# A change to a kernel

A Trainium2 kernel in raw Bass for eight cores. Each change is traced through the code before it is run; then its result is given, and at the end why.

## The inputs

From the reference program:

~~~python
D_MODEL = 1024
BATCH = 1
SEQ = 1024
DEPTH = 2
GRID_W = 64
CTX_LEN = 256
CONV_WIDTH = 512
CONV_K = 3
N_HEADS = 8
N_KV_HEADS = 2
GROUP = N_HEADS // N_KV_HEADS
HEAD_DIM = 64
ATTN_WIDTH = N_HEADS * HEAD_DIM
KV_WIDTH = N_KV_HEADS * HEAD_DIM
WINDOW = 128
BLOCK = 128
ROPE_THETA = 10000.0
ROPE_FREQS = HEAD_DIM // 4
EPS = 1e-6
NEG = -1e30
IN_COLS = 4 * CONV_WIDTH + 2 * ATTN_WIDTH + 2 * KV_WIDTH + 2 * D_MODEL
kernel_name = "hybrid_conv_swa_dit_block"
_drawn_inputs = setup_inputs
def setup_inputs(seed: int = 0) -> dict:
    key = jax.random.key(seed)
    ks = jax.random.split(key, 14)
    nrm = jax.random.normal
    f32 = jnp.float32
    return {
        "x": nrm(ks[0], (BATCH, SEQ, D_MODEL), f32),
        "c": nrm(ks[1], (BATCH, D_MODEL), f32),
        "ctx": nrm(ks[2], (BATCH, CTX_LEN, D_MODEL), f32),
        "c_ctx": nrm(ks[3], (D_MODEL,), f32),
        "norm_w": 1.0 + 0.02 * nrm(ks[4], (DEPTH, D_MODEL), f32),
        "w_mod": nrm(ks[5], (DEPTH, D_MODEL, 3 * D_MODEL), f32) * (0.5 * D_MODEL ** -0.5),
        "b_mod": 0.01 * nrm(ks[6], (DEPTH, 3 * D_MODEL), f32),
        "w_in": nrm(ks[7], (DEPTH, D_MODEL, IN_COLS), f32) * D_MODEL ** -0.5,
        "conv_w": nrm(ks[8], (DEPTH, CONV_K, CONV_WIDTH), f32) * CONV_K ** -0.5,
        "w_a_out": nrm(ks[9], (DEPTH, CONV_WIDTH, D_MODEL), f32) * CONV_WIDTH ** -0.5,
        "w_b_out": nrm(ks[10], (DEPTH, ATTN_WIDTH, D_MODEL), f32) * ATTN_WIDTH ** -0.5,
        "attn_sink": 0.5 * nrm(ks[11], (DEPTH, N_HEADS), f32),
        "w_o": nrm(ks[12], (DEPTH, D_MODEL, D_MODEL), f32) * D_MODEL ** -0.5,
        "final_norm_w": 1.0 + 0.02 * nrm(ks[13], (D_MODEL,), f32),
    }
def setup_inputs(seed=0):
    import zlib
    import numpy as np
    out = dict(_drawn_inputs(seed))
    spreads = {}
    factors = {'ctx': 5.613, 'norm_w': 7.302, 'b_mod': 6.476, 'attn_sink': 8.0, 'final_norm_w': 2.742}
    for name, (base, spread) in spreads.items():
        noise = np.random.default_rng([zlib.crc32(name.encode()), seed]).standard_normal(out[name].shape)
        drawn = base * np.exp(spread * noise) if base else spread * noise
        out[name] = __import__('jax').numpy.asarray(drawn.astype(out[name].dtype))
    for name, factor in factors.items():
        out[name] = (out[name] * factor).astype(out[name].dtype)
    return out
~~~

## The kernel

This version passes the check below. Parts that the changes do not touch are left out, as marked.

~~~python
import concourse.bass as bass
import numpy as np
from concourse import mybir
from contextlib import ExitStack
F32 = mybir.dt.float32
F32R = mybir.dt.float32r
BF16 = mybir.dt.bfloat16
ACT = mybir.ActivationFunctionType
ALU = mybir.AluOpType
AX = mybir.AxisListType
CORES = 8
D, SEQ, CTX, DEPTH, GRID_W = 1024, 1024, 256, 2, 64
CONV, CONV_K, HEADS, KV_HEADS, HD = 512, 3, 8, 2, 64
ATT, BLK, EPS, NEG = HEADS * HD, 128, 1e-6, -1e30
SCALE = HD ** -0.5
P = 128
KT = D // P
CT = CONV // P
PAIRS = HEADS // 2
BANK = 512
# ... lines 21 to 27 left out
WIN = 5 * BLK
LAT = 3 * BLK
MAIN = LAT + 2
OUTER = WIN - MAIN
HALF = OUTER // 2
STORE = MAIN + CTX
MIX = LAT + CTX
KEYS = WIN + CTX
CTX_BLK = WIN // BLK
OWN = 2 * BLK - HALF
V_C = 0
V_NW = V_C + 2 * KT
V_BM = V_NW + DEPTH * KT
V_CW = V_BM + DEPTH * 3 * KT
V_FN = V_CW + DEPTH * CONV_K * CT
# ... lines 43 to 45 left out
V_ALL = V_SEL + 2
RAW = 4
WS = 3
MORE = 2 * WS
BANKS = 4
EARLY = 2
XCHUNKS = 4
XK = KT // XCHUNKS
GROUPS, ROWS = 4, 32
CHUNK = KEYS // GROUPS
MID = 5
# ... lines 57 to 63 stand in the diff
        self.kind, self.layer, self.i, self.split = kind, layer, i, split
        self.parts = []
        self.raw = self.u = self.begins = self.ends = self.mod = None
    def ws(self):
        return self.u if self.u <= WS else (self.u - 1) % WS
# ... lines 69 to 72 left out
class Pair:
    def __init__(self, n, layer, tiles):
        self.n, self.layer, self.tiles = n, layer, tiles
        self.rows_after = self.sum_after = 0
    def early(self):
# ... lines 78 to 80 left out
        self.n, self.layer, self.pair, self.block = n, layer, pair, block
        lat = block < CTX_BLK
        self.keys = ([block - 1, block, block + 1] if lat else []) + [CTX_BLK, CTX_BLK + 1]
# ... lines 84 to 89 left out
        self.part = Part(2 * BLK)
class Plan:
    def __init__(self):
        self.items, self.tiles, self.pairs, self.steps = [], [], [], []
# ... lines 94 to 96 left out
    def new_tile(self, kind, layer, i, split=False):
# ... lines 98 to 106 left out
        if kind in "vk":
# ... lines 108 to 110 left out
        elif kind in ("wa", "wb"):
# ... lines 112 to 115 left out
        elif kind in ("wo", "wc"):
            spans = [(LAT, "h", 1, 0)] if kind == "wo" else [(CTX, "h", MAIN, LAT)]
        elif kind in ("C", "U"):
# ... lines 119 to 128 left out
    def build(self):
        it = self.items
        due = []
        for layer in range(DEPTH):
# ... lines 133 to 144 left out
            def fill(n):
                while n > 0 and (begun or todo):
                    if not begun:
                        kind, i = todo.pop(0)
                        begun.extend(self.tile(kind, layer, i))
                    slot = begun.pop(0)
                    if slot[1].kind == "Z" and not begun:
                        convolve()
                    it.append(slot)
                    if slot[1].kind == "U" and not begun:
                        conv.append(slot[1])
                    n -= 1 if slot[1].kind != "wa" or layer else 0.5
# ... lines 157 to 159 left out
            def modulate(n=1):
                for _ in range(n):
                    if not rows and firsts:
                        at, i = firsts.pop(0)
# ... lines 164 to 174 left out
            def queries(pair):
                slots = self.tile("q", layer, pair)
                return slots, [("stack", slots[0][1], n) for n in range(len(slots))]
            if layer == 0:
                k, v = self.tile("k", 0, 0), self.tile("v", 0, 0)
                slots, stacks = queries(0)
                keys = k[0][1]
                early = [self.pair(0, j, KT + j) for j in range(KT)]
                def rows_at(j):
                    return [("row", early[j], 0), ("row", early[j], 1)] if j < KT else []
                def summed(j):
                    return [("modsum", early[j]), ("modk", j), ("norm0", j)] if j < KT else []
# ... lines 187 to 205 stand in the diff
                v, k = self.tile("v", 1, 0), self.tile("k", 1, 0)
                qs = [queries(pair) for pair in range(3)]
                it += [wc[0], ("stat", 1, 0), wc[1], wc[2], ("rstd", 1, 0)]
                while due:
                    it.append(("modsum", due.pop(0)))
# ... lines 211 to 220 left out
                keys = k[0][1]
# ... lines 222 to 226 left out
            for pair in range(PAIRS):
                for block in blocks:
                    st = self.step(layer, pair, block)
                    it.append(("scores", st))
                    stacks = []
                    if layer and pair + 1 < PAIRS:
                        stacks = qs[pair + 1][1]
                    if layer == 0 and block == blocks[-1] and pair + 1 < PAIRS:
                        fill(len(begun))
                        slots, stacks = queries(pair + 1)
# ... lines 237 to 253 left out
            for i in range(KT // 2):
                for kind, j in (("gb", 2 * i), ("gb", 2 * i + 1)):
                    it += self.tile(kind, layer, j)
# ... lines 257 to 265 left out
            for j in range(KT):
                it += self.tile("wo", layer, j)
                if layer == 0:
                    modulate()
            if layer == 0:
# ... lines 271 to 277 stand in the diff
        for n, item in enumerate(self.items):
            if item[0] == "row":
                t = item[1].tiles[item[2]]
                t.mod, self.mods = self.mods, self.mods + 1
                t.begins = t.ends = n
# ... lines 283 to 291 left out
            if item[0] in ("slot", "av"):
# ... lines 293 to 299 left out
                else:
                    part.s, part.bank, part.turn = slots, ring % BANKS, ring // BANKS
                    slots, ring = slots + 1, ring + 1
            if item[0] == "slot":
                t, part = item[1], item[1].parts[item[2]]
                if t.kind in "kq" and (part.src == "o" or part.col != MAIN):
                    part.rope, ropes = ropes, ropes + 1
                if t.kind in ("Z", "zb"):
                    part.tanh, tanhs = tanhs, tanhs + 1
                    if item[2] == 0:
                        self.th_tiles.append(t)
# ... lines 311 to 329 stand in the diff
            self.low_after.setdefault(low, []).append(t)
            self.split_after.setdefault(after, []).append(t)
            t.begins = after
        self.tiles.sort(key=lambda t: t.begins)
        for n, t in enumerate(self.tiles):
            t.raw = n
        self.tables_after = max(t.raw for pair in self.pairs if pair.early() for t in pair.tiles)
        early = {t.raw for pair in self.pairs if pair.early() for t in pair.tiles}
        last_split = [[t for t in self.split if t.ws() == w][-1] for w in range(WS)]
# ... lines 339 to 354 stand in the diff
            if RAW <= t.slot < RAW + MORE and not before:
                self.raw_before[t.raw] = last_split[(t.slot - RAW) // 2]
# ... lines 357 to 362 stand in the diff
    def find(self, kind, layer, i):
        return next(t for t in self.tiles if (t.kind, t.layer, t.i) == (kind, layer, i))
def norm_parts(layer):
    if layer == 0:
        return [("x", 0, MAIN, 0), ("x", MAIN, CTX, MAIN), ("o", 0, OUTER, STORE)]
# ... lines 368 to 374 left out
def build(nc, plan, xs_in, xo_in, vec_in, cos_in, sin_in, mask_in, wt, out):
    stack = ExitStack()
    with stack:
        def sb(name, shape, dt=F32):
            return stack.enter_context(nc.sbuf_tensor(name, shape, dt))
# ... lines 380 to 387 left out
        ident, ident_b, ones = sb("ident", [P, P]), sb("ident_b", [P, P], BF16), sb("ones", [P, P])
        mask = sb("mask", [P, 6, BLK], BF16)
        cos_s, sin_s = sb("cos_s", [P, WIN]), sb("sin_s", [P, WIN])
        eps = sb("eps", [P, 1])
        vec = sb("vec", [P, V_ALL])
# ... lines 393 to 399 stand in the diff
        z0 = zone([("more", [P, MORE, KT * P], F32)], [("ws", [P, WS, 2, KT * P], F32R)])
        more, ws = z0["more"], z0["ws"]
        hS = sb("hS", [P, 2, KT, STORE], F32R)
        z6 = zone([("mid", [P, MID, KT * P], F32)],
                  [("kS", [P, 2, KV_HEADS, KEYS], F32R), ("v_all", [P, KEYS // BLK, KV_HEADS, P], F32R)])
        mid, kS, v_all = z6["mid"], z6["kS"], z6["v_all"]
        z5 = zone([("early", [P, EARLY, KT * P], F32)], [("szb", [P, PAIRS, MIX], F32)])
        early, szb = z5["early"], z5["szb"]
# ... lines 408 to 425 left out
        yS, xs, yf, h_own, x_own = (z1[n] for n in ("yS", "xs", "yf", "h_own", "x_own"))
        xo, vraw, k_raw, k_shuf, k_out, m = (z2[n] for n in ("xo", "vraw", "k_raw", "k_shuf", "k_out", "m"))
# ... lines 428 to 431 left out
        pp = stack.enter_context(nc.psum_tensor("pp", [P, BANKS, BANK], F32))
        pS = stack.enter_context(nc.psum_tensor("pS", [P, 3 * BANK], F32))
        pM = stack.enter_context(nc.psum_tensor("pM", [P, BANK], F32))
        def sem(name):
# ... lines 436 to 444 stand in the diff
        mm_done = sem("mm_done")
        slot_read = sems("slot_read", BANKS + 2)
# ... lines 447 to 454 stand in the diff
            sem(n) for n in ("rope_cos", "rope_shuf", "rope_sin", "rope_out", "st_hi", "st_lo"))
        v_turned, v_hi, v_lo = sem("v_turned"), sem("v_hi"), sem("v_lo")
        scores_done, mx_ready, negm_ready, sinkin_ready, exp_done, den_ready, rden_ready, p_ready = (
            sem(n) for n in ("scores_done", "mx_ready", "negm_ready", "sinkin_ready", "exp_done",
                             "den_ready", "rden_ready", "p_ready"))
        turn_done, pt_hi, pt_lo, half_ready, att_done = (
            sem(n) for n in ("turn_done", "pt_hi", "pt_lo", "half_ready", "att_done"))
        tanh_done, pads_zero, conv_step, y_hi, y_lo = (
            sem(n) for n in ("tanh_done", "pads_zero", "conv_step", "y_hi", "y_lo"))
        m_done, m_hi, x1_got, x_kept, xw_ready, out_ready, out_sent = (
            sem(n) for n in ("m_done", "m_hi", "x1_got", "x_kept", "xw_ready", "out_ready", "out_sent"))
# ... lines 466 to 470 left out
        def wait_summed(eng, part):
            eng.wait_ge(mm_done, part.s + 1)
# ... lines 473 to 480 left out
        def conv_cols(part, n):
            if n:
                return slice(part.pos, part.pos + part.w)
            at = part.pos and MAIN
# ... lines 485 to 499 left out
        def m_before(layer, d, n):
            return 2 * d + n if layer == 0 else 2 * KT + d
# ... lines 502 to 508 stand in the diff
            return 3 * k + part if layer == 0 else 3 * KT + part * KT + k
        def h_of(part):
            return hO if part.src == "o" else hS
        def squares(k):
# ... lines 513 to 520 stand in the diff
        def stat_before(layer):
            return sum(STATS[n] for n in range(layer))
        def raw_tile(t):
            if t.slot < RAW:
                return raw[:, t.slot]
# ... lines 526 to 537 left out
        def wait_split(eng, t):
            eng.wait_ge(w_lo[t.ws()], t.ws_turn())
# ... lines 540 to 553 left out
        x_av = {layer: [st for st in plan.steps if st.layer == layer][-1].part for layer in range(DEPTH)}
# ... lines 555 to 559 left out
        def rope_cols(t, part):
            at = MAIN if part.src == "o" else part.col
            return slice(at, at + part.w)
        def rope_places(t, part):
            if t.kind == "k":
                at = part.pos - CTX if part.src == "o" else part.pos
                places = [(k_raw, part.pos), (k_shuf, at), (k_out, at)]
            else:
                places = [(tensor, part.pos) for tensor in (q_raw, q_shuf, q_out)]
            if part.rope is None:
                places = places[:1]
            return [tensor[:, at:at + part.w] for tensor, at in places]
# ... lines 572 to 584 left out
        def runs(blocks):
            out_ = []
            for n, b in enumerate(blocks):
                if out_ and out_[-1][1] + out_[-1][2] == b:
                    out_[-1][2] += 1
                else:
                    out_.append([n, b, 1])
            return out_
        @block.sync
        def _(sp):
            def load(t):
# ... lines 596 to 605 stand in the diff
                k = slice(n * XK, (n + 1) * XK)
                sp.dma_start(xs[:, k], xs_in[:, k]).then_inc(x_got[n], 16)
                sp.dma_start(xo[:, k], xo_in[:, k]).then_inc(x_got[n], 16)
            for t in plan.tiles:
                load(t)
                if t.raw == plan.tables_after:
                    sp.dma_start(cos_s[:], cos_in).then_inc(tab_got, 16)
                    sp.dma_start(sin_s[:], sin_in).then_inc(tab_got, 16)
                    sp.dma_start(mask_f[:], mask_in).then_inc(tab_got, 16)
            for h in range(2):
                sp.wait_ge(out_ready, h + 1)
                k = slice(h * KT // 2, (h + 1) * KT // 2)
                sp.dma_start(out[:, k], h_own[:, k, 0:BLK]).then_inc(out_sent, 16)
            sp.wait_ge(out_sent, 32)
        @block.gpsimd
        def _(pool):
            for t, value in ((silu_p, 0.0), (ident, 0.0), (ident_b, 0.0), (ones, 1.0), (eps, EPS)):
                pool.memset(t[:], value).then_inc(const_ready, 1)
            pool.wait_ge(const_ready, 3)
            for mat in (ident, ident_b):
                pool.affine_select(out=mat[:], in_=mat[:], compare_op=ALU.not_equal, fill=1.0,
                                   base=0, pattern=[[-1, P]], channel_multiplier=1)\
                    .then_inc(const_ready, 1)
        @block.scalar
        def _(act):
            def split_after(n):
                for t in plan.split_after.get(n, []):
                    if t.ws_before() is not None:
                        wait_used(act, plan.split[t.ws_before()])
                    wait_raw(act, t)
# ... lines 636 to 642 stand in the diff
                wait_roped(t, part)
                if t.layer:
                    act.wait_ge(scores_done, steps_before(1, 0))
                    for before in plan.mid_last[:4]:
                        wait_raw_free(act, before)
                else:
                    wait_used(act, plan.split[WS])
# ... lines 650 to 664 left out
            def take_raw(t, part):
                wait_summed(act, part)
                if t.kind == "q" and q_before(t):
                    act.wait_ge(st_lo, q_before(t).parts[-1].stack + 1)
# ... lines 669 to 672 left out
            act.wait_ge(vec_got, 16)
            act.activation(silu_t[:], vec[:, V_C:V_C + 2 * KT], ACT.Tanh, scale=0.5).then_inc(silu_tanh, 1)
            act.preload_act_table(ACT.Sqrt)
            for at, item in enumerate(plan.items):
# ... lines 677 to 682 stand in the diff
                    act.activation(to[:, 0:STORE], xs[:, k, :], ACT.Square).then_inc(sq_ready, 1)
                    act.activation(to[:, STORE:KEYS], xo[:, k, :], ACT.Square).then_inc(sq_ready, 1)
                elif kind == "stat":
                    layer, n = item[1:]
                    a, w = stat_parts(1)[n] if layer else (0, CHUNK)
                    act.wait_ge(const_ready, 7)
                    act.wait_ge(sum_done, stat_before(layer) + n + 1)
                    act.activation(acc[:, a:a + w] if layer else grouped(), pS[:, n * BANK:n * BANK + w], ACT.Sqrt,
                                   bias=eps[:, 0:1], scale=1.0 / D).then_inc(rms_ready, 1)
                elif kind == "spread":
                    for h in range(2):
                        act.wait_ge(spread_done, h + 1)
                        act.activation(acc[:, 2 * h * CHUNK:2 * (h + 1) * CHUNK].rearrange("p (g t) -> p g t", g=2),
                                       pp[:, 2 * h:2 * h + 2, 0:CHUNK], ACT.Copy, scale=1.0 / ROWS)\
                            .then_inc(acc_ready, 1)
                elif kind == "table":
                    act.preload_act_table(ACT.Exp)
                elif kind == "own":
                    for k in range(KT):
                        act.wait_ge(own_t, k + 1)
                        act.activation(h_own[:, k, :], h_own[:, k, :], ACT.Identity,
                                       bias=modv[:, 1, k, 0:1]).then_inc(own_ready, 1)
                elif kind == "row":
                    pair, e = item[1:]
                    if e:
# ... lines 708 to 716 stand in the diff
                        act.wait_ge(xn_ready, norm_before(0, part, k) + 1)
                        act.activation((hS if name == "x" else hO)[:, 0, k, col:col + w], hf[:, part, 0:w],
# ... lines 719 to 725 stand in the diff
                        act.activation(x_own[:], x1[:, :, OWN:OWN + BLK], ACT.Copy).then_inc(x_kept, 1)
                    _, col, w, _ = norm_parts(layer)[part]
                    s = 1 if col == MAIN else 0
                    for k in range(k0, k1):
# ... lines 730 to 733 left out
                        act.activation(hS[:, 0, k, col:col + w], h, ACT.Identity, bias=shift)\
                            .then_inc(hh_ready, 1)
# ... lines 736 to 814 left out
                elif kind == "scores":
# ... lines 816 to 820 left out
                    for h in range(2):
                        act.activation(prob[:, h, 0:st.W], pS[:, h * st.W:(h + 1) * st.W], ACT.Exp,
                                       bias=negm[:, b, h:h + 1], scale=SCALE,
# ... lines 824 to 852 left out
                elif kind == "final":
                    act.wait_ge(sum_done, stat_before(2) + 1)
                    act.activation(acc[:, 0:BLK], pS[:, 0:BLK], ACT.Sqrt, bias=eps[:, 0:1], scale=1.0 / D)\
                        .then_inc(rms_ready, 1)
                split_after(at)
        @block.vector
        def _(dve):
            def rope(t, part):
                before, shuf, after = rope_places(t, part)
                dve.wait_ge(tab_got, 48)
                wait_read(dve, part)
                dve.tensor_tensor(after, before, cos_s[:, rope_cols(t, part)], ALU.mult).then_inc(rope_cos, 1)
# ... lines 865 to 877 stand in the diff
                    for a, b, n in key_cols(t, part):
                        for g in range(KV_HEADS):
                            own = slice(g * HD, (g + 1) * HD)
# ... lines 881 to 893 left out
            def low(t):
# ... lines 895 to 907 left out
            def lowered(layer, part, k, h):
                name, col, w, _ = norm_parts(layer)[part]
                s = 1 if col == MAIN else 0
                to = hS if name == "x" else hO
# ... lines 912 to 916 left out
            def convolve(t):
# ... lines 918 to 932 left out
                elif layer or i:
                    split = ya_before(CT if layer else i)
                    dve.wait_ge(y_lo, split)
                    dve.wait_ge(y_hi, split)
                w = BLK if layer else STORE
                for tap in range(CONV_K):
                    at = V_CW + (layer * CONV_K + tap) * CT + i
# ... lines 940 to 942 left out
                    else:
                        dve.scalar_tensor_tensor(out=cv[:, 0:w], in0=cu[:, tap:tap + w],
                                                 scalar=vec[:, at:at + 1], in1=cv[:, 0:w],
                                                 op0=ALU.mult, op1=ALU.add).then_inc(conv_step, 1)
                    dve.wait_ge(conv_step, conv_at(layer, i, tap + 2))
# ... lines 948 to 953 stand in the diff
                                     in0=silu_t[:].rearrange("p (s k) -> p s k", s=2), scalar=1.0,
                                     in1=vec[:, V_C:V_C + 2 * KT].rearrange("p (s k) -> p s k", s=2),
                                     op0=ALU.add, op1=ALU.mult).then_inc(silu_ready, 1)
# ... lines 957 to 978 stand in the diff
                            dve.wait_ge(hl_ready, norm_before(0, part, k - 1) + 1)
                        scaled(0, part, k, hf[:, part])
                        if k == part == 0:
                            low(plan.split[0])
                    lowered(0, 0, k, hf[:, 0])
                    if k:
                        dve.wait_ge(hl_ready, norm_before(0, 2, k - 1) + 1)
# ... lines 986 to 988 left out
                    if k == KT - 1:
                        dve.wait_ge(hl_ready, 3 * KT)
# ... lines 991 to 996 left out
                elif kind == "modv":
                    layer, t0, t1 = item[1:]
                    first = layer * 3 * KT + t0
# ... lines 1000 to 1007 left out
                    last.then_inc(modv_ready, 1)
                    dve.wait_ge(modv_ready, group)
                    if layer:
# ... lines 1011 to 1015 left out
                        last.then_inc(moda_ready, 1)
                    if item[3] == 3 * KT:
                        g = modv[:, layer, 2 * KT:3 * KT, 0:1 if layer else 2]
                        dve.tensor_scalar(g, g, 0.25, None, ALU.mult).then_inc(modg_ready, 1)
                elif kind == "rstd":
                    layer, n = item[1:]
# ... lines 1022 to 1028 stand in the diff
                        dve.scalar_tensor_tensor(out=h_own[:, k, :], in0=x1[:, k, c],
                                                 scalar=mod_a[:, 1, k, 0:1], in1=acc[:, c],
# ... lines 1031 to 1037 stand in the diff
                        if part * KT + k >= 4:
                            dve.wait_ge(hl_ready, n - 3)
                        scaled(layer, part, k, hf1[:, n % 4])
# ... lines 1041 to 1043 left out
                elif kind == "slot":
# ... lines 1045 to 1057 left out
                    elif t.kind in ("Z", "zb"):
# ... lines 1059 to 1063 left out
                        to = th[:, c] if t.kind == "Z" else szb[:, t.i, mix(part)]
# ... lines 1065 to 1072 left out
                    elif t.kind == "B":
# ... lines 1074 to 1076 left out
                        to = yf[:, t.i, :] if layer else cv[:, c]
# ... lines 1078 to 1200 left out
        def _(pe):
# ... lines 1202 to 1224 left out
            def project(t, n):
# ... lines 1226 to 1235 left out
                for k in range(kts):
# ... lines 1237 to 1239 left out
                    if t.split:
                        a = {"h": hS, "o": hO, "y": yS}[part.src]
                        hi, lo = halves(t, 0)[:, at:at + P], halves(t, 1)[:, at:at + P]
# ... lines 1243 to 1265 left out
            for item in plan.items:
# ... lines 1267 to 1280 left out
                elif kind == "modsum":
                    pair = item[1]
                    pe.wait_ge(rows_kept, pair.n + 1)
                    wait(pe, modv_ready, pair.sum_after)
                    for e, t in enumerate(pair.tiles):
                        at = 2 * (t.layer * 3 * KT + t.i)
                        last = pe.matmul(pM[:, at:at + 2], rows_s[:, e * P:(e + 1) * P], vec[:, V_SEL:V_SEL + 2],
                                         start=True, stop=True)
                    last.then_inc(mod_done, 1)
# ... lines 1290 to 1296 stand in the diff
                elif kind == "spread":
                    pe.wait_ge(rstd_ready, 1)
                    for g in range(GROUPS):
                        rows = slice(g * ROWS, (g + 1) * ROWS)
                        last = pe.matmul(pp[:, g, 0:CHUNK], ones[rows, :], grouped()[rows, :], start=True, stop=True)
                        if g % 2:
                            last.then_inc(spread_done, 1)
                elif kind == "first":
                    kind, k = item[1:]
# ... lines 1306 to 1320 stand in the diff
                    layer, n = item[1:]
                    a, w = stat_parts(layer)[n]
                    pe.wait_ge(sq_added, added_before(0, KT, n))
                    pe.wait_ge(pt_lo, next(st for st in plan.steps if st.layer == layer).rounds0)
                    pe.matmul(pS[:, n * BANK:n * BANK + w], ones[:], acc[:, a:a + w],
                              start=True, stop=True).then_inc(sum_done, 1)
# ... lines 1327 to 1329 left out
                elif kind == "vturn":
# ... lines 1331 to 1335 left out
                    for r in range(V_ROUNDS[layer]):
                        for n, b in enumerate(blocks[4 * r:4 * r + 4]):
                            at = r * BANK + n * BLK
# ... lines 1339 to 1361 left out
                elif kind == "turn":
                    st = item[1]
                    pe.wait_ge(p_ready, 2 * st.n + 2)
                    for r in range(st.rounds):
                        for t in range(2 * r, min(2 * r + 2, len(st.keys))):
                            for h in range(2):
                                at = (2 * t + h) * BLK
# ... lines 1369 to 1420 left out
    plan = Plan()
# ... lines 1422 to 1428 left out
        kind, layer, i = t.kind, t.layer, t.i
        if kind in ("wa", "wb"):
# ... lines 1431 to 1441 left out
    for core in range(CORES):
        win = padded[core * BLK:core * BLK + WIN]
        main = np.concatenate([win[HALF:HALF + MAIN], ctx[0]])
        outer = np.concatenate([win[:HALF], win[HALF + MAIN:]])
        cos_t, sin_t = rope_tables(core)
        vec = np.concatenate([channels(a) for a in (c, c_ctx, norm_w, b_mod, conv_w, final_norm_w)]
                             + [np.broadcast_to(attn_sink.reshape(1, -1), (P, DEPTH * HEADS)), edges(core), row_places()],
                             axis=1)
# ... lines 1450 to 1456 left out
~~~

## The check

Each version is built for the chip and then run in the instruction-level simulator with its race detector on. The run must end, and the outputs must be finite and agree with the reference within bounds. A version can fail by a data race, a semaphore race, a deadlock, NaN or inf, wrong values, a read of memory that it has not written, or a refusal by the build. The simulator fills memory that was never written with NaN and refuses most reads of bytes that still belong to an earlier tile.

## Change 1, to the kernel above

~~~diff
--- before.py
+++ after.py
@@ -57,7 +57,7 @@
 class Part:
     def __init__(self, w, src=None, col=None, pos=None):
         self.w, self.src, self.col, self.pos = w, src, col, pos
-        self.rope = self.rotated = self.stack = None
+        self.rope = self.stack = None
         self.off, self.frees, self.turn = 0, True, 0
 class Tile:
     def __init__(self, kind, layer, i, split):
@@ -187,19 +187,20 @@
                 def first(kind, j):
                     return [("first", kind, j)]
                 it += [("square", j) for j in range(KT)]
-                it += [("stat", 0, 0), ("rstd", 0, 0), ("spread",)]
-                it += rows_at(0) + summed(0) + first("k", 0) + rows_at(1) + summed(1)
-                it += first("v", 0) + first("k", 1) + first("v", 1) + first("q", 0) + rows_at(2) + first("q", 1)
-                it += summed(2) + rows_at(3)
-                for j in range(2, KT):
-                    it += first("k", j) + summed(j + 1) + rows_at(j + 2) + first("v", j) + first("q", j)
-                it += [("table",)] + k + v + slots
+                it += [("stat", 0, 0), ("rstd", 0, 0), ("table",)] + rows_at(0) + [("spread",)] + summed(0) + rows_at(1)
+                it += first("k", 0) + summed(1) + first("v", 0) + rows_at(2) + first("k", 1) + summed(2)
+                it += first("v", 1) + rows_at(3) + first("k", 2) + summed(3) + first("v", 2) + first("q", 0)
+                it += rows_at(4) + first("q", 1) + summed(4) + first("k", 3) + first("q", 2) + first("v", 3)
+                it += rows_at(5) + first("q", 3)
+                for j in range(4, KT):
+                    it += summed(j + 1) + first("k", j) + first("v", j) + rows_at(j + 2) + first("q", j)
+                it += k + slots + v + [("stack", keys, 0)]
                 fill(1)
+                it.append(("stack", keys, 1))
+                fill(1)
+                it += [("stack", keys, 2), ("vturn", 0)] + stacks
+                fill(3)
                 modulate()
-                it.append(("vturn", 0))
-                fill(1)
-                it += stacks + [("stack", keys, n) for n in range(3)]
-                fill(3)
                 blocks, n_fill = [1, 2, 3, CTX_BLK, CTX_BLK + 1], (2, 1)
             else:
                 wc = [self.tile("wc", 0, j)[0] for j in range(KT)]
@@ -271,7 +272,7 @@
                 modulate(2 * len(firsts) + len(rows))
         it.append(("final",))
     def number(self):
-        slots = ring = ropes = rotated = stacks = splits = tanhs = 0
+        slots = ring = ropes = stacks = splits = tanhs = 0
         self.mods_before = {}
         self.th_tiles = []
         self.raw_before = {}
@@ -311,19 +312,24 @@
             if item[0] == "stack":
                 part = item[1].parts[item[2]]
                 part.stack, stacks = stacks, stacks + 1
-                if part.rope is not None:
-                    part.rotated, rotated = rotated, rotated + 1
         self.split = [t for t in self.tiles if t.split]
         for t in self.split:
             t.u, splits = splits, splits + 1
         self.split_after, self.low_after = {}, {}
-        at = {item[0:1] + (item[1].n,) if item[0] == "modsum" else item: n for n, item in enumerate(self.items)
-              if item[0] in ("modsum", "modk", "norm0")}
-        opening = [(at["modsum", 0], None), (at["modsum", 1], at["modk", 1]), (at["norm0", 1], at["norm0", 1]),
-                   (at["norm0", 5], at["norm0", 5])]
+        at = {}
+        for n, item in enumerate(self.items):
+            if item[0] == "modsum":
+                at["modsum", item[1].n] = n
+            elif item[0] in ("modk", "norm0"):
+                at[item] = n
+            elif item[0] == "stack" and item[1].layer == 0 and item[1].i == 0:
+                at["stack", item[1].kind, item[2]] = n
+        placed = [(at["modk", 0], None), (at["norm0", 0], at["norm0", 0]), (at["norm0", 2], at["norm0", 2]),
+                  (at["norm0", 6], at["norm0", 6]), (at["stack", "k", 0], at["stack", "k", 0]),
+                  (at["stack", "k", 2], at["stack", "k", 2]), (at["stack", "q", 1], at["stack", "q", 1])]
         for t in self.split:
-            if t.u <= WS:
-                after, low = opening[t.u]
+            if t.u < len(placed):
+                after, low = placed[t.u]
             else:
                 after = self.split[t.ws_before()].ends
                 low = next(n for n in range(after + 1, len(self.items)) if self.items[n][0] in ("slot", "norm"))
@@ -339,16 +345,20 @@
         attended = max(n for n, item in enumerate(self.items) if item[0] == "av" and item[1].layer == 0)
         keyed = next(n for n, item in enumerate(self.items)
                      if item[0] == "vturn" and item[1] or item[0] == "stack" and (item[1].kind, item[1].layer) == ("k", 1))
+        self.attended = attended
         users = [[] for _ in range(RAW + MORE + EARLY + MID)]
-        free = [-1] * RAW + [last_split[n // 2].ends for n in range(MORE)] + [-1] * EARLY + [attended] * MID
+        free = [-1] * RAW + [last_split[n // 2].ends for n in range(MORE)] + [-1] * (EARLY + MID)
         for t in self.tiles:
             def allowed(slot):
                 if RAW <= slot < RAW + MORE:
                     return last_split[(slot - RAW) // 2].raw < t.raw
                 if slot >= RAW + MORE + EARLY:
-                    return t.begins > attended and t.ends < keyed
+                    return t.raw in early or t.begins > attended and t.ends < keyed
                 return slot < RAW or t.raw in early
-            t.slot = min(filter(allowed, range(RAW + MORE + EARLY + MID)), key=lambda slot: free[slot])
+            def order(slot):
+                late = slot >= RAW + MORE + EARLY and t.raw not in early
+                return max(free[slot], attended) if late else free[slot], slot if t.raw not in early else -slot
+            t.slot = min(filter(allowed, range(RAW + MORE + EARLY + MID)), key=order)
             free[t.slot] = t.begins if t.split else t.ends
             before = users[t.slot]
             self.raw_before[t.raw] = before[-1] if before else None
@@ -357,6 +367,8 @@
             t.raw_use = len(before)
             before.append(t)
         self.mid_last = [users[n][-1] for n in range(RAW + MORE + EARLY, RAW + MORE + EARLY + MID)]
+    def after_attention(self, t, before):
+        return t.begins > self.attended and (before is None or before.begins < self.attended)
     def last(self, kind, layer, i=None):
         return [t for t in self.tiles if t.kind == kind and t.layer == layer
                 and i in (None, t.i)][-1].parts[-1]
@@ -393,7 +405,7 @@
         silu_t, silu_p = sb("silu_t", [P, 2 * KT]), sb("silu_p", [P, KT, ROWS])
         rows_s = sb("rows_s", [P, 2 * P])
         modv, mod_a = sb("modv", [P, DEPTH, 3 * KT, 2]), sb("mod_a", [P, DEPTH, KT, 2])
-        nsink = sb("nsink", [P, DEPTH * HEADS])
+        nsink, nw_b = sb("nsink", [P, DEPTH * HEADS]), sb("nw_b", [P, 2, KT])
         mx, negm, sinkin, sinkexp, rsum, rden = (
             sb(n, [P, 2, 2]) for n in ("mx", "negm", "sinkin", "sinkexp", "rsum", "rden"))
         raw = sb("raw", [P, RAW, KT * P])
@@ -436,9 +448,9 @@
             return stack.enter_context(nc.semaphore(name))
         def sems(name, n):
             return [sem(f"{name}{i}") for i in range(n)]
-        const_ready, vec_got, tab_got, silu_tanh, silu_ready, mask_ready, nsink_ready = (
+        const_ready, vec_got, tab_got, silu_tanh, silu_ready, mask_ready, nsink_ready, half_bias = (
             sem(n) for n in ("const_ready", "vec_got", "tab_got", "silu_tanh", "silu_ready",
-                             "mask_ready", "nsink_ready"))
+                             "mask_ready", "nsink_ready", "half_bias"))
         x_got = sems("x_got", XCHUNKS)
         raw_got = sems("raw_got", RAW + MORE + EARLY + MID)
         w_hi, w_lo = sem("w_hi"), sems("w_lo", WS + 1)
@@ -447,8 +459,8 @@
         row_done, rows_kept, mod_done, modv_ready, moda_ready, modg_ready, own_t, own_ready = (
             sem(n) for n in ("row_done", "rows_kept", "mod_done", "modv_ready", "moda_ready", "modg_ready",
                              "own_t", "own_ready"))
-        sq_ready, sq_used, sq_added, sum_done, rms_ready, rstd_ready, spread_done, acc_ready = (
-            sem(n) for n in ("sq_ready", "sq_used", "sq_added", "sum_done", "rms_ready", "rstd_ready",
+        sq_ready, sqv_ready, sq_used, sq_added, sum_done, rms_ready, rstd_ready, spread_done, acc_ready = (
+            sem(n) for n in ("sq_ready", "sqv_ready", "sq_used", "sq_added", "sum_done", "rms_ready", "rstd_ready",
                              "spread_done", "acc_ready"))
         xn_ready, hh_ready, hl_ready = (sem(n) for n in ("xn_ready", "hh_ready", "hl_ready"))
         rope_cos, rope_shuf, rope_sin, rope_out, st_hi, st_lo = (
@@ -502,7 +514,7 @@
         def sq_before(layer, j, n):
             if layer < 0:
                 return 2 * j + n
-            return 2 * KT + (2 * layer + n) * KT + j
+            return 2 * KT - 2 + (2 * layer + n) * KT + j
         def added_before(layer, j, n):
             return (KT - 1) * (2 * layer + n) + max(j - 1, 0)
         def norm_before(layer, part, k):
@@ -513,8 +525,6 @@
             return acc if k % 3 == 2 else sq[:, k % 3]
         def grouped():
             return sq[:, 1, CHUNK:2 * CHUNK]
-        def moda_count(layer, k):
-            return k + 1 if layer == 0 else KT + 1
         def rows_of(pair):
             return pS[:, 2 * BANK:2 * BANK + 2 * P] if pair.early() else pM[:, P:3 * P]
         STATS = {0: 1, 1: 2, 2: 1}
@@ -596,10 +606,10 @@
                 before = plan.raw_before[t.raw]
                 if RAW <= t.slot < RAW + MORE and before:
                     wait_used(sp, before)
+                elif t.slot >= RAW + MORE + EARLY and plan.after_attention(t, before):
+                    wait_summed(sp, x_av[0])
                 elif before:
                     wait_raw_free(sp, before)
-                elif t.slot >= RAW + MORE + EARLY:
-                    wait_summed(sp, x_av[0])
                 sp.dma_start(raw_tile(t), wt[t.raw]).then_inc(raw_got[t.slot], 16)
             sp.dma_start(vec[:], vec_in).then_inc(vec_got, 16)
             for n in range(XCHUNKS):
@@ -636,7 +646,7 @@
                     act.activation(halves(t, 0), raw_tile(t), ACT.Copy).then_inc(w_hi, 1)
             def wait_roped(t, part):
                 if part.rope is not None:
-                    act.wait_ge(rope_out, part.rotated + 1)
+                    act.wait_ge(rope_out, part.rope + 1)
                 else:
                     wait_read(act, part)
             def stack_k(t, part):
@@ -677,6 +687,8 @@
                 kind = item[0]
                 if kind == "square":
                     k = item[1]
+                    if k == KT - 1:
+                        continue
                     act.wait_ge(x_got[k // XK], 32)
                     to = squares(k)
                     wait(act, sq_used, k - 2)
@@ -708,9 +720,17 @@
                         act.wait_ge(row_done, pair.tiles[1].mod + 1)
                         wait(act, mod_done, pair.n)
                         act.activation(rows_s[:], rows_of(pair), ACT.Copy).then_inc(rows_kept, 1)
+                elif kind == "modk":
+                    k = item[1]
+                    act.wait_ge(mod_done, plan.mods_before[item])
+                    act.wait_ge(half_bias, 2)
+                    act.activation(modv[:, 0, k, :], pM[:, 2 * k:2 * k + 2], ACT.Identity,
+                                   bias=vec[:, V_BM + k:V_BM + k + 1], scale=0.5)
+                    act.activation(mod_a[:, 0, k, :], pM[:, 2 * (KT + k):2 * (KT + k) + 2], ACT.Identity,
+                                   bias=nw_b[:, 1, k:k + 1], scale=nw_b[:, 0, k:k + 1]).then_inc(modv_ready, 1)
                 elif kind == "norm0":
                     k = item[1]
-                    act.wait_ge(moda_ready, moda_count(0, k))
+                    act.wait_ge(modv_ready, k + 1)
                     for part in range(3):
                         name, col, w, _ = norm_parts(0)[part]
                         s = 1 if col == MAIN else 0
@@ -719,7 +739,7 @@
                                        ACT.Identity, bias=modv[:, 0, k, s:s + 1]).then_inc(hh_ready, 1)
                 elif kind == "norm":
                     layer, part, k0, k1 = item[1:]
-                    act.wait_ge(moda_ready, moda_count(layer, 0))
+                    act.wait_ge(moda_ready, 1)
                     if layer:
                         wait_summed(act, plan.last("wc" if part else "wo", 0))
                     if (layer, part) == (1, 1):
@@ -865,13 +885,12 @@
                 dve.stream_shuffle(shuf, before, list(range(16, 32)) + list(range(16))).then_inc(rope_shuf, 1)
                 dve.wait_ge(rope_shuf, part.rope + 1)
                 dve.tensor_tensor(shuf, shuf, sin_s[:, rope_cols(t, part)], ALU.mult).then_inc(rope_sin, 1)
+                dve.wait_ge(rope_cos, part.rope + 1)
+                dve.wait_ge(rope_sin, part.rope + 1)
+                dve.tensor_tensor(after, after, shuf, ALU.add).then_inc(rope_out, 1)
             def stack_low(t, part):
                 if part.rope is not None:
-                    _, shuf, after = rope_places(t, part)
-                    dve.wait_ge(rope_cos, part.rope + 1)
-                    dve.wait_ge(rope_sin, part.rope + 1)
-                    dve.tensor_tensor(after, after, shuf, ALU.add).then_inc(rope_out, 1)
-                    dve.wait_ge(rope_out, part.rotated + 1)
+                    dve.wait_ge(rope_out, part.rope + 1)
                 dve.wait_ge(st_hi, part.stack + 1)
                 r = roped(t, part)
                 if t.kind == "k":
@@ -948,6 +967,9 @@
             dve.wait_ge(vec_got, 16)
             dve.tensor_scalar(nsink[:], vec[:, V_SINK:V_SINK + DEPTH * HEADS], -1.0, None, ALU.mult)\
                 .then_inc(nsink_ready, 1)
+            dve.tensor_scalar(nw_b[:, 0, :], vec[:, V_NW:V_NW + KT], 0.5, None, ALU.mult).then_inc(half_bias, 1)
+            dve.scalar_tensor_tensor(out=nw_b[:, 1, :], in0=vec[:, V_BM + KT:V_BM + 2 * KT], scalar=1.0,
+                                     in1=vec[:, V_NW:V_NW + KT], op0=ALU.add, op1=ALU.mult).then_inc(half_bias, 1)
             dve.wait_ge(silu_tanh, 1)
             dve.wait_ge(const_ready, 1)
             dve.scalar_tensor_tensor(out=silu_p[:, :, 0:2].rearrange("p k s -> p s k"),
@@ -957,22 +979,16 @@
             dve.wait_ge(silu_ready, 1)
             for at, item in enumerate(plan.items):
                 kind = item[0]
-                if kind == "modk":
+                if kind == "square" and item[1] == KT - 1:
                     k = item[1]
-                    dve.wait_ge(mod_done, plan.mods_before[item])
-                    for t in (k, KT + k):
-                        last = dve.scalar_tensor_tensor(
-                            out=modv[:, 0, t, :], in0=pM[:, 2 * t:2 * t + 2], scalar=0.5,
-                            in1=vec[:, V_BM + t:V_BM + t + 1].broadcast_to([P, 2]), op0=ALU.mult, op1=ALU.add)
-                    last.then_inc(modv_ready, 1)
-                    dve.wait_ge(modv_ready, k + 1)
-                    dve.scalar_tensor_tensor(
-                        out=mod_a[:, 0, k, :], in0=modv[:, 0, KT + k, :], scalar=1.0,
-                        in1=vec[:, V_NW + k:V_NW + k + 1].broadcast_to([P, 2]), op0=ALU.add, op1=ALU.mult)\
-                        .then_inc(moda_ready, 1)
+                    dve.wait_ge(x_got[k // XK], 32)
+                    to = squares(k)
+                    dve.wait_ge(sq_used, k - 2)
+                    dve.tensor_tensor(to[:, 0:STORE], xs[:, k, :], xs[:, k, :], ALU.mult).then_inc(sqv_ready, 1)
+                    dve.tensor_tensor(to[:, STORE:KEYS], xo[:, k, :], xo[:, k, :], ALU.mult).then_inc(sqv_ready, 1)
                 elif kind == "norm0":
                     k = item[1]
-                    dve.wait_ge(moda_ready, moda_count(0, k))
+                    dve.wait_ge(modv_ready, k + 1)
                     for part in range(2):
                         dve.wait_ge(acc_ready, part + 1)
                         if k:
@@ -1022,7 +1038,7 @@
                     a, w = stat_parts(1)[n]
                     reciprocal(layer, n, acc[:, a:a + w] if layer else grouped())
                 elif kind == "own":
-                    dve.wait_ge(moda_ready, moda_count(1, 0))
+                    dve.wait_ge(moda_ready, 1)
                     dve.wait_ge(rstd_ready, stat_before(1) + 1)
                     c = slice(OWN - 1, OWN + BLK + 1)
                     for k in range(KT):
@@ -1031,7 +1047,7 @@
                                                  op0=ALU.mult, op1=ALU.mult).then_inc(own_t, 1)
                 elif kind == "norm":
                     layer, part, k0, k1 = item[1:]
-                    dve.wait_ge(moda_ready, moda_count(layer, 0))
+                    dve.wait_ge(moda_ready, 1)
                     dve.wait_ge(rstd_ready, stat_before(layer) + part + 1)
                     for k in range(k0, k1):
                         n = norm_before(layer, part, k)
@@ -1290,7 +1306,11 @@
                 elif kind == "square":
                     k = item[1]
                     for g in range(GROUPS):
-                        pe.wait_ge(sq_ready, sq_before(-1, k, int((g + 1) * CHUNK > STORE)) + 1)
+                        outer = int((g + 1) * CHUNK > STORE)
+                        if k == KT - 1:
+                            pe.wait_ge(sqv_ready, outer + 1)
+                        else:
+                            pe.wait_ge(sq_ready, sq_before(-1, k, outer) + 1)
                         last = pe.matmul(pS[g * ROWS:(g + 1) * ROWS, 0:CHUNK], ones[:, 0:ROWS],
                                          squares(k)[:, g * CHUNK:(g + 1) * CHUNK], start=(k == 0), stop=(k == KT - 1))
                     last.then_inc(sum_done if k == KT - 1 else sq_used, 1)
@@ -1306,15 +1326,18 @@
                     t = plan.find(kind, 0, 0)
                     if k == 0:
                         pe.wait_ge(acc_ready, 2)
-                        wait_split(pe, t)
+                        pe.wait_ge(w_hi, t.u + 1)
                     for n, part in enumerate(t.parts):
-                        pe.wait_ge(hl_ready, norm_before(0, n, k) + 1)
+                        pe.wait_ge(hh_ready, norm_before(0, n, k) + 1)
                         o = src(part)
                         a, c = h_of(part), slice(part.col, part.col + part.w)
                         hi, lo = (halves(t, x)[:, k * P:(k + 1) * P] for x in range(2))
                         pe.matmul(o, hi, a[:, 0, k, c], start=(k == 0 and n < 2), stop=False, skip_group_check=True)
-                        pe.matmul(o, hi, a[:, 1, k, c], start=False, stop=False, skip_group_check=True)
-                        last = pe.matmul(o, lo, a[:, 0, k, c], start=False, stop=(k == KT - 1), skip_group_check=True)
+                        if k == n == 0:
+                            wait_split(pe, t)
+                        pe.matmul(o, lo, a[:, 0, k, c], start=False, stop=False, skip_group_check=True)
+                        pe.wait_ge(hl_ready, norm_before(0, n, k) + 1)
+                        last = pe.matmul(o, hi, a[:, 1, k, c], start=False, stop=(k == KT - 1), skip_group_check=True)
                         if k == KT - 1 and part.frees:
                             last.then_inc(mm_done, 1)
                 elif kind == "stat" and item[1]:
~~~

### Trace

**Step 1. Hunks in order.**
- `Part`: drops `rotated`.
- Layer 0 opening: squares, stat, rstd, table, rows, spread, sums and "first" items are reordered. The slots go from `k + v + slots` to `k + slots + v`; stacks and `vturn` are interleaved with fills.
- `number`: drops `rotated`; splits 0 to 6 are placed explicitly.
- Slot choice: the five mid slots accept early row tiles; `after_attention` is new.
- `nw_b` [P, 2, KT]; semaphores `half_bias`, `sqv_ready`.
- `sq_before` loses 2; `moda_count` is removed.
- Loader waits follow `after_attention`.
- The scalar engine takes over `modk`; the vector engine takes over square 7.
- The last rope add moves into `rope`.
- PE: `sqv_ready` for square 7; "first" runs hi·hi, lo·hi, hi·lo.

**Step 2. Square 7.** The buffer is `squares(7)` = `sq[:, 1]`, since 7 % 3 = 1. Its last user is k=4. The vector engine executes `dve.wait_ge(sq_used, k - 2)`, that is 5, which PE reaches after squares 0 to 4. PE waits `sqv_ready` 1 or 2. ACT raises `sq_ready` 14 times, which matches `2 * KT - 2`. Its `continue` skips `split_after` at that item, but the placed splits begin at `modk` 0. `grouped()` lies in the same buffer, and ACT writes it only after `sum_done`. Closed.

**Step 3. Is the new `modk` right, and legal?** With bias b and norm weight w, the old value was (0.5·p + b + 1)·w. The new one is p·(0.5w) + (b+1)·w, with `nw_b[:, 0]` = 0.5w and `nw_b[:, 1]` = (b+1)w. The columns `V_BM + KT` and `V_NW` are layer 0's. A per-partition scale and bias, with a PSUM input, suit ACT. ACT waits `half_bias` 2, which only the two vector instructions raise. `modv_ready` now counts both engines, but the vector engine waits `modv_ready` 8 at `norm0` 7 before its later `modv` increments. The printed `moda_ready` waits become 1, in agreement with the old `KT + 1` less the KT removed increments. No fault here.

**Step 4. Table and rope.** The Exp set is loaded after the Sqrt of `stat`; the following calls printed are Copy and Identity, which the Trainium skill's ScalarE page places in every set ("ScalarE: Activation LUTs"). In `rope`, the add waits `rope_cos` and `rope_sin` at `part.rope + 1`, and both stackers wait `rope_out` at the same number. Rope numbers follow slot order, which is also the order of execution. Closed.

**Step 5. Rows and sums.** `rows_at(j)` stands before `summed(j)` everywhere: rows 4 before sum 4, rows 5 before the loop's sum 5, rows 7 in trip j=5 before sum 7 in trip j=6. `rows_s` is rewritten after `wait(act, mod_done, pair.n)`. No cycle.

**Step 6. "first" waits.** For k=0, n=0 PE waits `w_hi` at `t.u + 1`, then `wait_split` before the first lo operand, then `hl_ready` before `a[:, 1]`. The `hh_ready` wait is 3k + n + 1, the order in which ACT raises it. All operands are covered.

**Step 7. Does `mm_done` still name the right tile?** A consumer executes `eng.wait_ge(mm_done, part.s + 1)`. The printed branch of `number` gives `part.s` from `slots` in the order of "slot" items. Formerly that order was k, v, q. The new items are `k + slots + v`, so q is numbered before v.

The increments come from PE at `if k == KT - 1 and part.frees: last.then_inc(mm_done, 1)`. The last trip, j=7, is `summed(8)` (empty), `first("k", 7)`, `first("v", 7)`, `rows_at(9)` (empty), `first("q", 7)`. The increments thus arrive in the order k, v, q.

Suppose k and v each free two banks, their third part sharing a bank as `n < 2` suggests, and q two. The k increments are 1 and 2, v's are 3 and 4, q's are 5 and 6. The q parts, numbered second, hold s = 2 and 3. The wait for q's first part is therefore `mm_done >= 3`, met by v's first part. The second waits for 4, met by v's second. The v parts wait for 5 and 6, which is merely late.

**Step 8. Does anything else order q's readers after `first("q", 7)`?** `take_raw` begins with `wait_summed(act, part)`, and its q extra, `st_lo`, applies only to an earlier q tile. The vector engine's rope waits `wait_read`, which follows that ACT copy. The remaining lines of `take_raw` and lines 293 to 299 are left out; they could number q apart, and the verdict rests on the printed numbering. PE finishes matmuls in program order, so count 4 proves v done and says nothing of the q products issued behind it.

After count 4, PE still has q's k=7 products to run, while ACT may read q's bank. The PSUM page of the Trainium skill makes a TensorE write and a ScalarE read of one bank and quadrant at once a collision. Even when ACT is late, no semaphore orders the two. The finding: q's accumulator may be read while its last products are being written.

**Step 9. Does the same number harm weight reuse?** `wait_used` is not printed. If it rests on `part.s`, the count that ACT waits for ahead of split 6, which takes q's pair of weight buffers since (6 − 1) % 3 = 2, would be too low too, but ACT has by then passed v's waits for 5 and 6. Split 6 is placed behind stack q 1, so it adds nothing earlier.

**Step 10. Mid slots.** Early tiles prefer the highest slot. By hand: row tiles 0a, 0b take 16, 15; 1a, 1b take 14, 13; 2a takes 12; pair 4 reuses 16 and 15. Row 7a falls on 12, the first mid slot, which overlays the start of `kS`. ACT waits `row_done` for every pair before its first stack, so `kS` as stacked is safe. Split 3, placed after `norm0` 6, precedes `rows_at(7)`. The layer 0 line `wait_used(act, plan.split[WS])` in `stack_k` hints that its halves may lie in `kS`; `halves` is left out, so this stays a second suspicion. Later tiles wait on `x_av[0]` or on the prior user; that closes.

**Step 11. Deadlock?** ACT at stack k 0 waits for split 3 to be used, while its tile's slots come after that item. PE does not execute "stack", and the banks it needs are released by the slot reads before it. Two parts are given by the two `fill(1)` calls before `vturn`. No cycle is seen.

**Step 12. Weighing.** The arithmetic and new semaphores hold. The mismatch between slot order (k, q, v) and increment order (k, v, q) leaves the q bank read unordered against PE's last writes; the possible overlay of split 3 on row tile 7 would also be an unordered access. The forecast is a data race, reported first on q's PSUM bank, subject to the unseen numbering lines.

Verdict before the run: it fails with a data race (chance of passing: 27 in 100).

### Result

The version failed with a data race.

~~~text
RaceCondition: Single-core race (core 0)
WRITE(kS) without proper synchronization with prior op READ(mid) which is PE instruction #301, but this WRITE is only synchronized with PE instructions through #282.
Prior Instruction I-4196 :  PE Matmult out=[dt.float32@pS_set+1024:[[1536, 32], [1, 128]]] in=[dt.float32@mid_set:[[5120, 128], [1, 128]], dt.float32@silu_p_set:[[256, 128], [1, 32]]] start_tensor_calc=True stop_tensor_calc=False tile_size=(128, 32) tile_position=(0, 0) 
Current Instruction I-553 : ACT Activation out=[dt.float32r@kS_set:[[3584, 128], [1, 1024]]] in=[dt.float32@raw_set+2048:[[4096, 128], [1, 1024]], 0, 1, 0] func=ActivationFunctionType.Copy  update:S[w_hi]++1
~~~

## Trying a fix

Step 10 found it: row tile 7a in mid slot 12 (PE #301) is read after `norm0` 6, where split 3's `w_hi` copy writes `kS`; #282 is sum 6. Mid must close to early tiles from split 3 on. Step 7's likely count mismatch is mended too.

~~~diff
--- before.py
+++ after.py
@@ -193,6 +193,7 @@
                 it += rows_at(4) + first("q", 1) + summed(4) + first("k", 3) + first("q", 2) + first("v", 3)
                 it += rows_at(5) + first("q", 3)
-                for j in range(4, KT):
+                for j in range(4, KT - 1):
                     it += summed(j + 1) + first("k", j) + first("v", j) + rows_at(j + 2) + first("q", j)
+                it += first("k", KT - 1) + first("q", KT - 1) + first("v", KT - 1)
                 it += k + slots + v + [("stack", keys, 0)]
                 fill(1)
@@ -354,5 +355,6 @@
                     return last_split[(slot - RAW) // 2].raw < t.raw
                 if slot >= RAW + MORE + EARLY:
-                    return t.raw in early or t.begins > attended and t.ends < keyed
+                    return (t.raw in early and t.begins < self.split[WS].begins
+                            or t.begins > attended and t.ends < keyed)
                 return slot < RAW or t.raw in early
             def order(slot):
~~~

By the printed order 7a and 7b now take slots 11 and 10, after row tiles 2b and 3a. All remaining mid reads by early row tiles belong to pairs up to 6, whose sums ACT awaits before split 3. The last products now raise `mm_done` as k, q, v, the order of the slots. Hidden numbering of banks or an unseen wait in the reordered stacks could still fail; passing is somewhat more likely than not. Chance of passing: 62 in 100.

The patched version passed the check.

The run confirms that the patched order passes; it was not run on a chip. The slot hunk cures the overlap: row tile 7a leaves `mid` for slot 11, and 7b, which by the printed order stood in slot 11 and never in `mid`, moves to slot 10. "Mid must close to early tiles from split 3 on" is too wide: only the slots that split 3's halves cover need closing. The `first` hunk rests on left-out numbering, as its "likely" says; no run tested either hunk alone.

## Why change 1 failed

The deciding rule comes from the code: bytes that tensors of one aliased zone share need an ordering between the last read through one and the next write through the other. Before the change, `t.begins > attended` kept the early row tiles out of `mid`. The overview page calls unsynchronised access to the same memory by independent engines a hazard. A chip could lose row 7's weights or the split's hi half (not run).

The trace in hindsight. The forecast of a data race was right, but the trace ranked the wrong place first. Step 10 held the real one: "Row 7a falls on 12", with split 3 earlier. It was left as "a second suspicion" because `halves` is not printed; the message settles that the hi half lies in `kS`.

Step 12 is false where it says "reported first on q's PSUM bank". The report names `mid` and `kS`.

Steps 7 and 8 rest partly on left-out numbering lines. Their order mismatch, slots k, q, v against increments k, v, q, follows from the printed branch, but no run shows it as a race. The patched version does not have it: its last trip runs k, q, v.

The patched version keeps the stack and fill order and its run ends, which supports step 11.

To carry over. When a slot allocator is allowed to place new tiles in a zone that aliases other tensors, check every tenant of those bytes, including temporary weight halves, against each new tile's load and last read.
